# A change to a kernel

A Trainium2 kernel in raw Bass. Each change is traced through the code before it is run; then its result is given, and at the end why.

## The inputs

From the reference program:

~~~python
D_MODEL = 1024
BATCH = 1
SEQ = 1024
DEPTH = 1
DEC_BATCH = 8
DEC_SEQ = 4
PAST_LEN = 8192
PAGE_SIZE = 128
PLE_DIM = 256
GDN_WIDTH = D_MODEL // 2
GDN_HEAD_DIM = 128
GDN_HEADS = GDN_WIDTH // GDN_HEAD_DIM
GDN_QKV_DIM = 3 * GDN_WIDTH
GDN_CONV = 4
GDN_CHUNK = 64
SC_WIDTH = D_MODEL - GDN_WIDTH
SC_CONV = 3
D_FF = 4 * D_MODEL
EPS = 1e-6
OFF_QKV = 0
OFF_A = OFF_QKV + GDN_QKV_DIM
OFF_B = OFF_A + GDN_HEADS
OFF_Z = OFF_B + GDN_HEADS
OFF_SC_B = OFF_Z + GDN_WIDTH
OFF_SC_C = OFF_SC_B + SC_WIDTH
OFF_SC_H = OFF_SC_C + SC_WIDTH
IN_DIM = OFF_SC_H + SC_WIDTH
kernel_name = "hymba_gdn_shortconv_decode_step"
_drawn_inputs = setup_inputs
def setup_inputs(seed: int = 0) -> dict:
    key = jax.random.key(seed)
    ks = jax.random.split(key, 24)
    f32 = jnp.float32
    nrm = lambda k_, shape, scale: jax.random.normal(k_, shape, f32) * scale
    gain = lambda k_, shape: 1.0 + 0.02 * jax.random.normal(k_, shape, f32)
    a_init = jax.random.uniform(ks[10], (DEPTH, GDN_HEADS), f32, 1.0, 16.0)
    dt = jnp.exp(jax.random.uniform(ks[11], (DEPTH, GDN_HEADS), f32, np.log(1e-3), np.log(1e-1)))
    return {
        "x_prompt": nrm(ks[0], (BATCH, SEQ, D_MODEL), 1.0),
        "x_sample": nrm(ks[1], (DEC_BATCH, DEC_SEQ, D_MODEL), 1.0),
        "state_gdn_conv": nrm(ks[2], (DEPTH, DEC_BATCH, GDN_CONV - 1, GDN_QKV_DIM), 1.0),
        "state_gdn": nrm(ks[3], (DEPTH, DEC_BATCH, GDN_HEADS, GDN_HEAD_DIM, GDN_HEAD_DIM), 0.3),
        "state_sc_conv": nrm(ks[4], (DEPTH, DEC_BATCH, SC_CONV - 1, SC_WIDTH), 1.0),
        "p_prompt": nrm(ks[5], (DEPTH, BATCH, SEQ, PLE_DIM), 1.0),
        "p_sample": nrm(ks[6], (DEPTH, DEC_BATCH, DEC_SEQ, PLE_DIM), 1.0),
        "norm_mix": gain(ks[7], (DEPTH, D_MODEL)),
        "w_in": nrm(ks[8], (DEPTH, D_MODEL, IN_DIM), D_MODEL ** -0.5),
        "w_conv_qkv": nrm(ks[9], (DEPTH, GDN_CONV, GDN_QKV_DIM), GDN_CONV ** -0.5),
        "a_log": jnp.log(a_init),
        "dt_bias": dt + jnp.log(-jnp.expm1(-dt)),
        "w_gdn_norm": gain(ks[12], (DEPTH, GDN_HEAD_DIM)),
        "w_conv_sc": nrm(ks[13], (DEPTH, SC_CONV, SC_WIDTH), SC_CONV ** -0.5),
        "w_out": nrm(ks[14], (DEPTH, D_MODEL, D_MODEL), D_MODEL ** -0.5),
        "norm_mlp": gain(ks[15], (DEPTH, D_MODEL)),
        "w_up": nrm(ks[16], (DEPTH, D_MODEL, D_FF), D_MODEL ** -0.5),
        "w_down": nrm(ks[17], (DEPTH, D_FF, D_MODEL), D_FF ** -0.5),
        "norm_ple": gain(ks[18], (DEPTH, D_MODEL)),
        "w_ple_gate": nrm(ks[19], (DEPTH, D_MODEL, D_MODEL), D_MODEL ** -0.5),
        "w_ple_proj": nrm(ks[20], (DEPTH, PLE_DIM, D_MODEL), PLE_DIM ** -0.5),
        "norm_f": gain(ks[21], (D_MODEL,)),
    }
def setup_inputs(seed=0):
    import zlib
    import numpy as np
    out = dict(_drawn_inputs(seed))
    spreads = {}
    factors = {'w_gdn_norm': 8.0, 'norm_mlp': 3.749, 'norm_ple': 8.0, 'norm_f': 2.747}
    for name, (base, spread) in spreads.items():
        noise = np.random.default_rng([zlib.crc32(name.encode()), seed]).standard_normal(out[name].shape)
        drawn = base * np.exp(spread * noise) if base else spread * noise
        out[name] = jnp.asarray(drawn.astype(out[name].dtype))
    for name, factor in factors.items():
        out[name] = (out[name] * factor).astype(out[name].dtype)
    return out
~~~

## The kernel

This version passes the check below. Parts that the changes do not touch are left out, as marked.

~~~python
import concourse.bass as bass
from concourse import mybir
from contextlib import ExitStack
P = 128
D = 1024
KD = D // P
TP = 1024
NB = 8
NT = 4
TS = NB * NT
T = TP + TS
TH = T // 3
NTT = TP // P
H = 4
GW = H * P
QKV = 3 * GW
NQ = QKV // P
SCW = D - GW
NSC = SCW // P
CW = 4
SW = 3
PAD = CW - 1
SEG = PAD + NT
PRE = PAD + TP + NB * SEG
CV = PRE - PAD
FF = 4 * D
FC = 4
NFC = FF // P // FC
PLE = 256
KP = PLE // P
EPS = 1e-6
OFF_A = QKV
OFF_Z = OFF_A + 2 * H
OFF_SB = OFF_Z + GW
OFF_SC = OFF_SB + SCW
OFF_SH = OFF_SC + SCW
QSCALE = float(P) ** -0.5
LEVELS = 7
SQUARE = 5
NPAR = NTT + 1
STEPS = (["begin0", "prep_norm0", "prep_kk0", "prep_norm1", "prep_kk1", "prep_x0", "prep_x1"]
         + [f"{w}{x}_{l}" for l in range(1, LEVELS) for w, x in (("y", 0), ("y", 1), ("z", 0), ("z", 1))]
         + [f"{s}{x}" for x in range(2) for s in ("s_in", "s_solve", "s_out", "s_norm")])
BODY_MM = 4 * KD * 9
FILL = {"begin0": 50, "prep_norm0": 38, "prep_norm1": 38, "prep_kk0": 16, "prep_kk1": 21, "prep_x0": 4, "prep_x1": 2,
# ... lines 46 to 50 left out
def fill_range(step):
    at = sum(FILL[s] for s in STEPS[:STEPS.index(step)])
    return at, at + FILL[step]
def thirds_after(step):
    a, b = fill_range(step)
    return [t for t in range(12) if a < 24 * (t + 1) <= b]
class Signals:
    def __init__(self, sem):
# ... lines 59 to 124 left out
        self.at_made = sem("at_made")
        self.x_updated = sem("x_updated")
        self.ktok_made = sem("ktok_made")
        self.r_vec = sem("r_vec")
# ... lines 129 to 183 left out
def trunk(nc, x_p, x_s, st_qkv, st_gdn, st_sc, p_p, p_s, norm_mix, w_in, w_cq, a_log, dt_bias, w_gn, w_cs,
# ... lines 185 to 187 left out
    ALU, ACT = mybir.AluOpType, mybir.ActivationFunctionType
    MUL, ADD, SUB, MAX, MIN = ALU.mult, ALU.add, ALU.subtract, ALU.max, ALU.min
    ds = bass.ds
    z_dram = nc.dram_tensor("z_spill", (H, P, T), f32, kind="Internal").ap()
    y_dram = nc.dram_tensor("ysc_spill", (NSC * P, T), f32, kind="Internal").ap()
# ... lines 193 to 199 left out
    with ctx:
        def sb(name, shape, dt=f32, scope=ctx):
            return scope.enter_context(nc.sbuf_tensor(name, shape, dt))
        def sem(name):
            return ctx.enter_context(nc.semaphore(name))
# ... lines 205 to 251 left out
        S = sb("S", [P, H, P], scope=mixer)
        Tb = [sb(f"Tb{i}", [P, H, P], scope=mixer) for i in range(5)]
        kn = [sb(f"kn{x}", [P, H, P], scope=mixer) for x in range(2)]
        AT = [sb(f"AT{x}", [P, H, P], scope=mixer) for x in range(2)]
        PT = [sb(f"PT{x}", [P, H, P], scope=mixer) for x in range(2)]
        qg = [sb(f"qg{x}", [P, H, P], scope=mixer) for x in range(2)]
        X = [sb(f"X{x}", [P, H, P], scope=mixer) for x in range(2)]
        XT = [sb(f"XT{x}", [P, H, P], scope=mixer) for x in range(2)]
# ... lines 260 to 285 left out
        pg = [ctx.enter_context(nc.psum_tensor(f"pg{i}", [P, 512], f32)) for i in range(3)]
        bk = [ctx.enter_context(nc.psum_tensor(f"bk{i}", [P, 512], f32)) for i in range(5)]
# ... lines 288 to 291 left out
        sm = Signals(sem)
        def at(base, p=0, step=1):
            return base if isinstance(p, int) and p == 0 else p * step + base
        def twelfths(b, p, q):
            return at(12 * b + q, p, 24)
        def cols(n):
            return slice(n * TH, (n + 1) * TH)
        def tokens(t):
            return P if t < NTT else TS
        def heads(ap):
            return ap.rearrange("p (h t) -> p h t", h=H)
        def spread(ap, n):
            return ap[:, :, None].to_broadcast([ap.shape[0], ap.shape[1], n])
        def samples(ap):
            return ap[:, PAD + TP:PRE].rearrange("p (b s) -> p b s", s=SEG)
        def sample_cv(ap):
            return samples(ap)[:, :, 0:NT]
        def flat(ap):
            return ap[:, :, :].rearrange("p h t -> p (h t)")
        SMALL = H * TS
        def hsmall(ap):
            return ap.rearrange("p (h t) -> p h t", h=H)
        U_QKV, U_B, U_OUT = 1, 1 + NQ, 1 + NQ + 16
        U_MLP = U_OUT + KD
        U_PLE = U_MLP + 8 * NFC
        N_UNITS = U_PLE + 10
        def up_unit(c):
            return U_MLP if c == 0 else U_MLP + 4 + 8 * (c - 1)
        def down_unit(c):
            return U_MLP + 8 * (c + 1) if c < NFC - 1 else U_MLP + 8 * NFC - 4
        MLP_ORDER = [("up", 0)]
# ... lines 323 to 326 left out
        LAST_TILES = (range(0, 2), range(2, 5), range(5, NTT + 1))
        def last_product(hf, g):
            return (g // 3, g % 3) if hf == 0 else (g % 4, g // 4)
        WIDE = 2 * P
        CHAIN_ABS, CHAIN_LOG_A, CHAIN_G = 3, 20, 23
        PARAMS = 16 * (6 + CW + SW)
        ZEROED = 5
        STATES_OUT = 16 * (1 + 6 + 2)
        MASKS = 1
# ... lines 336 to 338 left out
            def load_w(b, p, src, kt):
                if b >= 2 or not isinstance(p, int):
                    sp.wait_ge(sm.w_lo_made, at(b - 1, p, 2))
                dst = w_raw[b % 2][:, :, :].rearrange("p (k d) m -> p k (d m)", k=kt)
                sp.dma_start(dst, src).then_inc(raw_in[b % 2], 16)
# ... lines 344 to 354 left out
            def load(dst, src):
                sp.dma_start(dst, src, allow_slow_non_contiguous=True).then_inc(sm.params_in, 16)
# ... lines 357 to 390 left out
            sp.dma_start(XT[1][:, :, TS:2 * TS], y_dram[:, TP:T].rearrange("(h p) t -> p h t", p=P)) \
                .then_inc(sm.zs_loaded, 16)
            for i in range(NSC):
                part = rest if i < NSC - 1 else slice(0, TP)
                sp.dma_start(qkv[:, H + i, part], y_dram[i * P:(i + 1) * P, part]).then_inc(sm.yt_loaded, 16)
            for i in range(H):
                sp.dma_start(qkv[:, 2 * H + i, rest], z_dram[i, :, rest]).then_inc(sm.zt_loaded, 16)
            sp.wait_ge(sm.s_updated, 4 * (NTT + 1))
            sp.dma_start(os_p[0, 0].rearrange("h d e -> d h e"), S[:, :, :]).then_inc(sm.states_out, 16)
            sp.wait_ge(sm.so_copied, 4)
            for i, buf in enumerate((kn[1], AT[1], PT[1])):
                f = slice(i * GW, (i + 1) * GW)
                flat = buf[:, :, :].rearrange("p h t -> p (h t)")
                sp.dma_start(oc_p[0, 0, :, f], flat[0:PAD, :]).then_inc(sm.states_out, 16)
                sp.dma_start(oc_s[0, :, :, f].rearrange("b w f -> (b w) f"),
                             flat[PAD:PAD * (NB + 1), :]).then_inc(sm.states_out, 16)
            flat = qg[1][:, :, :].rearrange("p h t -> p (h t)")
            sp.dma_start(osc_p[0, 0], flat[0:2, :]).then_inc(sm.states_out, 16)
            sp.dma_start(osc_s[0].rearrange("b w f -> (b w) f"), flat[2:2 * (NB + 1), :]) \
                .then_inc(sm.states_out, 16)
            sp.wait_ge(sm.o_made, NTT + 2)
            def load_xcol(x, i):
                f = ds(i * WIDE + x * P, P)
                sp.dma_start(x_col[x][:, 0:NTT, :], x_p[0].rearrange("(t p) d -> p t d", p=P)[:, :, f]) \
                    .then_inc(xcol_in[x], 16)
                sp.dma_start(x_col[x][0:TS, NTT, :], x_s.rearrange("b t d -> (b t) d")[:, f]) \
                    .then_inc(xcol_in[x], 16)
            for x in range(2):
                f = slice(x * P, (x + 1) * P)
                sp.dma_start(x_col[x][:, 0:NTT, :], x_p[0].rearrange("(t p) d -> p t d", p=P)[:, :, f]) \
                    .then_inc(xcol_in[x], 16)
                sp.dma_start(x_col[x][0:TS, NTT, :], x_s.rearrange("b t d -> (b t) d")[:, f]) \
                    .then_inc(xcol_in[x], 16)
            for h in range(H):
                sp.wait_ge(sm.s_out_made, 2 * (h + 1))
                sp.dma_start(os_s[0, :, h, :, :].rearrange("b d e -> d b e"), S_in[:, h, :, :]) \
                    .then_inc(sm.sample_states_out, 16)
            sp.wait_ge(sm.sample_states_out, 16 * H)
            with sp.Fori(1, KD // 2) as i:
                for x in range(2):
                    load_w(U_OUT + x, i, wout_v[:, :, ds(i * WIDE + x * P, P)], KD)
                    sp.wait_ge(sm.xcol_turned, at(x - 1, i, 2))
                    load_xcol(x, i)
            for kind, c in MLP_ORDER:
                if kind == "up":
                    with sp.Fori(0, FC // 2) as i:
                        for x in range(2):
                            load_w(up_unit(c) + x, i, wup_v[:, :, ds(i * WIDE + (c * FC + x) * P, P)], KD)
                else:
                    with sp.Fori(0, 2) as i:
                        for x in range(2):
                            load_w(down_unit(c) + x, i,
                                   wdn_v[:, c * FC:(c + 1) * FC, ds(i * 2 * WIDE + x * WIDE, WIDE)], FC)
            for hf in range(2):
                with sp.Fori(0, 2) as i:
                    for x in range(2):
                        load_w(U_PLE + 5 * hf + x, i,
                               wg_v[:, :, ds(i * WIDE + (4 * hf + x) * P, P)], KD)
                load_w(U_PLE + 5 * hf + 4, 0, wp_v[:, :, hf * 4 * P:(hf + 1) * 4 * P], KP)
                if hf == 0:
                    sp.wait_ge(sm.mm_done, 12 * U_PLE)
                    for t in range(NTT + 1):
                        src = p_p[0, 0, t * P:(t + 1) * P, :] if t < NTT else p_s[0].rearrange("b t d -> (b t) d")
                        sp.dma_start(p_tok[t][0:tokens(t), :], src).then_inc(sm.p_loaded, 16)
            for t in range(NTT + 1):
                sp.wait_ge(sm.y_act, t + 1)
                sp.wait_ge(sm.y_dve, t + 1)
                dst = y_p[0, t * P:(t + 1) * P, :] if t < NTT else y_s.rearrange("b t d -> (b t) d")
                sp.dma_start(dst, y_tok[t % 3][0:tokens(t), :]).then_inc(y_sent[t % 3], 16)
            for i in range(3):
                sp.wait_ge(y_sent[i], 16 * 3)
        @block.tensor
        def _(pe):
            mm, turn = nc.tensor.matmul, nc.tensor.transpose
            def group(b, p, q, s, bank, terms):
                if 12 * b + q - 2 * s > 0:
                    pe.wait_ge(sm.evacuated, twelfths(b, p, q - 2 * s))
                for i, (w, a) in enumerate(terms):
                    last = mm(pg[bank][:, 0:TH], w, a, start=i == 0, stop=i == len(terms) - 1)
                last.then_inc(sm.mm_done, s)
            def panel_ready(b, p):
                pe.wait_ge(sm.w_lo_made, at(b + 1, p, 2))
            def parts(slot, kt, d, hi, lo, n):
                wh = w_hi[slot][:, :, :].rearrange("p (k d) m -> p k d m", k=kt)
                wl = w_lo[slot][:, :, :].rearrange("p (k d) m -> p k d m", k=kt)
                out = []
                for k in range(kt):
                    out += [(wh[:, k, d, :], hi[:, k, cols(n)]), (wh[:, k, d, :], lo[:, k, cols(n)]),
                            (wl[:, k, d, :], hi[:, k, cols(n)])]
                return out
            def unit(b, p, kt, hi, lo, ready=None, banks_out=None, then=None):
                panel_ready(b, p)
                per = KD // kt
                for d in range(per):
                    for n in range(3):
                        if ready is not None and d == 0:
                            pe.wait_ge(*ready(n))
                        if banks_out is not None and d == 0:
                            pe.wait_ge(sm.evacuated, banks_out[n])
                        s = 4 // per
                        group(b, p, (3 * d + n) * s, s, n, parts(b % 2, kt, d, hi, lo, n))
                        if then is not None and d == 0 and n == 1:
                            then()
            pe.wait_ge(sm.consts_made, 3)
            for t in range(NTT + 1):
                n = tokens(t)
                pe.wait_ge(x_loaded[t], 16)
                for hf in range(2):
                    i = 2 * t + hf
                    if i >= 4:
                        pe.wait_ge(sm.xw_made, i - 3)
                    for k in range(4):
                        f = slice((4 * hf + k) * P, (4 * hf + k + 1) * P)
                        last = turn(bk[i % 4][:, k * P:k * P + n], x_tok[t][0:n, f], ident[0:n, 0:n])
                    last.then_inc(sm.x_turned, 1)
                if t in (4, 7):
                    whole = 3 if t == 4 else 6
                    pe.wait_ge(sm.xlo_even, whole)
                    pe.wait_ge(sm.xlo_odd, whole)
                    panel_ready(0, 0)
                    g = (t - 4) // 3
                    group(0, 0, 4 * g, 4, g, parts(0, KD, 0, act_hi, act_lo, g))
            pe.wait_ge(sm.states_in, 32)
            for j in range(NQ):
                turn(bk[4][:, j * 24:(j + 1) * 24], st_in[:, j * P:(j + 1) * P], ident[0:24, 0:24])
            for j in range(NSC):
                last = turn(bk[4][:, 288 + j * 16:288 + (j + 1) * 16], sc_in[:, j * P:(j + 1) * P],
                            ident[0:16, 0:16])
            last.then_inc(sm.st_turned, 1)
            pe.wait_ge(sm.xlo_even, NTT + 1)
            pe.wait_ge(sm.xlo_odd, NTT + 1)
            group(0, 0, 8, 4, 2, parts(0, KD, 0, act_hi, act_lo, 2))
            pe.wait_ge(sm.rdiag_made, 3)
            pe.wait_ge(sm.xw_made, 2 * (NTT + 1))
            mm(bk[0][:, :], ones[:, :], Tb[0][:, :, :], start=True, stop=True)
            mm(bk[1][:, :], ones[:, :], Tb[1][:, :, :], start=True, stop=True)
            mm(bk[2][:, 0:TS], ones[0:TS, :], Tb[2][0:TS, 0, 0:TS], start=True, stop=True) \
                .then_inc(sm.r_spread, 1)
            pe.wait_ge(sm.evacuated, 12)
            pe.wait_ge(sm.r_ready, 3)
            for t in range(NTT + 1):
                last = turn(bk[0][0:tokens(t), t * 8:(t + 1) * 8], cv[0][0:8, t * P:t * P + tokens(t)],
                            ident[0:8, 0:8])
            last.then_inc(sm.ab_turned, 1)
            with pe.Fori(0, NQ // 2) as i:
                for x in range(2):
                    unit(U_QKV + x, i, KD, act_hi, act_lo)
            pe.wait_ge(sm.chain, CHAIN_LOG_A)
            pe.wait_ge(sm.masks_made, MASKS)
            mm(bk[0][:, 0:32], m_inc[:, :], log_a[:, 0:NTT, :], start=True, stop=True)
            mm(bk[0][0:TS, 32:36], m_smp[:, :], log_a[0:TS, NTT, :], start=True, stop=True)
            mm(bk[0][0:TS, 36:40], m_blk[:, :], log_a[0:TS, NTT, :], start=True, stop=True) \
                .then_inc(sm.g_summed, 1)
            with pe.Fori(0, NSC) as j:
                def fill(step):
                    a, b = fill_range(step)
                    for i in range(a, b):
                        m, r = divmod(i, KD * 9)
                        n, r = divmod(r, KD * 3)
                        if r == 0:
                            if n == 0:
                                panel_ready(U_B + m, 2 * j)
                            pe.wait_ge(sm.evacuated, twelfths(U_B + m, 2 * j, 4 * n - 8))
                        k, r = divmod(r, 3)
                        slot = (U_B + m) % 2
                        w = (w_hi, w_hi, w_lo)[r][slot][:, k, :]
                        last = mm(pg[n][:, 0:TH], w, (act_hi, act_lo, act_hi)[r][:, k, cols(n)],
                                  start=k == 0 and r == 0, stop=k == KD - 1 and r == 2)
                        if k == KD - 1 and r == 2:
                            last.then_inc(sm.mm_done, 4)
                def per_head(f):
                    for h in range(H):
                        last = f(h, slice(h * P, (h + 1) * P))
                    return last
                fill("begin0")
                for x in range(2):
                    c1 = 2 * j + x + 1
                    pe.wait_ge(sm.squared, 2 * c1)
                    if x == 0:
                        pe.wait_ge(sm.o_made, 2 * j + 1)
                    else:
                        pe.wait_ge(sm.at_made, 2 * j + 1)
                    mm(bk[0][:, :], ones[:, :], Tb[0][:, :, :], start=True, stop=True)
                    mm(bk[1][:, :], ones[:, :], Tb[1][:, :, :], start=True, stop=True)
                    pe.wait_ge(sm.diag_made, c1)
                    mm(bk[2][:, :], ones[:, :], X[x][:, :, :], start=True, stop=True) \
                        .then_inc(sm.norms_summed, 1)
                    fill(f"prep_norm{x}")
                    pe.wait_ge(sm.qk_made, 2 * c1)
                    per_head(lambda h, s: mm(bk[0][:, s], kn[x][:, h, :], kn[x][:, h, :], start=True, stop=True))
                    per_head(lambda h, s: mm(bk[1][:, s], kn[x][:, h, :], Tb[4][:, h, :], start=True, stop=True)) \
                        .then_inc(sm.kk_made, 1)
                    fill(f"prep_kk{x}")
                for x in range(2):
                    fill(f"prep_x{x}")
                for l in range(1, LEVELS):
                    for x in range(2):
                        n1 = at(2 * (l - 1) + x + 1, j, 12)
                        pe.wait_ge(sm.lt_made, n1)
                        pe.wait_ge(sm.x_copied if l == 1 else sm.x_updated,
                                   at(x + 1, j, 2) if l == 1 else at(4 * (l - 2) + 2 * x + 2, j, 22))
                        per_head(lambda h, s: mm(bk[x][:, s], Tb[2 + x][:, h, :], X[x][:, h, :],
                                                 start=True, stop=True)).then_inc(sm.y_mm, 1)
                        fill(f"y{x}_{l}")
                    for x in range(2):
                        zb, ztb = (bk[2], bk[3]) if x == 0 else (bk[4], bk[1])
                        pe.wait_ge(sm.ycopy_made, at(2 * (l - 1) + x + 1, j, 12))
                        if l < LEVELS - 1:
                            last = per_head(lambda h, s: mm(zb[:, s], XT[x][:, h, :], Tb[x][:, h, :],
                                                            start=True, stop=True))
                        if l >= SQUARE:
                            last = per_head(lambda h, s: mm(ztb[:, s], Tb[x][:, h, :], XT[x][:, h, :],
                                                            start=True, stop=True))
                        last.then_inc(sm.z_mm, 1)
                        fill(f"z{x}_{l}")
                for x in range(2):
                    c1 = 2 * j + x + 1
                    pe.wait_ge(sm.v_staged, c1)
                    pe.wait_ge(sm.x_updated, at(21 + x, j, 22))
                    pe.wait_ge(sm.s_updated, at(4 * x + 4, j, 8))
                    per_head(lambda h, s: turn(bk[4][:, s], kn[x][:, h, :], ident[:, :]))
                    per_head(lambda h, s: turn(bk[3][:, s], X[x][:, h, :], ident[:, :]))
                    per_head(lambda h, s: mm(bk[2][:, s], kn[x][:, h, :], S[:, h, :], start=True, stop=True)) \
                        .then_inc(sm.in_mm, 1)
                    fill(f"s_in{x}")
                    pe.wait_ge(sm.r_vec, 4 * c1)
                    if x == 1:
                        pe.wait_ge(sm.o_rs_made, 4 * j + 1)
                    per_head(lambda h, s: mm(bk[0][:, s], XT[x][:, h, :], Tb[0][:, h, :], start=True, stop=True)) \
                        .then_inc(sm.solve_mm, 1)
                    fill(f"s_solve{x}")
                    pe.wait_ge(sm.qg_made, 2 * j + x + 2)
                    pe.wait_ge(sm.vnew_made, c1)
                    pe.wait_ge(sm.ktok_made, c1)
                    pe.wait_ge(sm.o_made, 2 * j + x + 1)
                    def out_head(h, s):
                        mm(bk[1][:, s], S[:, h, :], qg[x][:, h, :], start=True, stop=False)
                        return mm(bk[1][:, s], Tb[1][:, h, :], PT[x][:, h, :], start=False, stop=True)
                    per_head(out_head)
                    per_head(lambda h, s: mm(bk[3][:, s], Tb[2][:, h, :], Tb[1][:, h, :], start=True, stop=True)) \
                        .then_inc(sm.out_mm, 1)
                    fill(f"s_out{x}")
                    pe.wait_ge(sm.o_squared, c1)
                    mm(bk[0][:, :], ones[:, :], Tb[4][:, :, :], start=True, stop=True).then_inc(sm.onorm_mm, 1)
                    fill(f"s_norm{x}")
            small = slice(0, H * TS)
            def hs(h):
                return slice(h * TS, (h + 1) * TS)
            T4 = [b[:, :, :].rearrange("p h t -> p (h t)") for b in Tb]
            knf, ATf, PTf, XTf, Xf = [b[0][:, :, :].rearrange("p h t -> p (h t)") for b in (kn, AT, PT, XT, X)]
            pe.wait_ge(sm.q_act, 2)
            pe.wait_ge(sm.q_dve, 1)
            pe.wait_ge(sm.o_made, NTT + 1)
            mm(bk[0][:, small], ones[:, :], T4[0][:, small], start=True, stop=True)
            mm(bk[1][:, small], ones[:, :], T4[1][:, small], start=True, stop=True)
            mm(bk[2][:, small], ones[0:TS, :], Xf[0:TS, small], start=True, stop=True).then_inc(sm.q_pe, 1)
            pe.wait_ge(sm.q_dve, 3)
            pe.wait_ge(sm.q_act, 6)
            for h in range(H):
                mm(bk[0][0:TS, hs(h)], knf[:, hs(h)], knf[:, hs(h)], start=True, stop=True)
            for h in range(H):
                mm(bk[1][0:TS, hs(h)], knf[:, hs(h)], T4[4][:, hs(h)], start=True, stop=True)
            for h in range(H):
                last = turn(bk[3][0:TS, h * P:(h + 1) * P], knf[:, hs(h)], ident[:, :])
            last.then_inc(sm.q_pe, 1)
            pe.wait_ge(sm.q_pool, 5)
            for h in range(H):
                last = turn(bk[0][0:TS, 256 + h * TS:256 + (h + 1) * TS], XTf[0:TS, hs(h)], ident[0:TS, 0:TS])
            last.then_inc(sm.q_pe, 1)
            pe.wait_ge(sm.q_dve, 7)
            pe.wait_ge(sm.sin_loaded, 16 * H)
            def against_state(h):
                for b in range(NB):
                    c = (h * NB + b) * 8
                    last = mm(bk[4][:, c:c + 8], S_in[:, h, b, :], T4[0][:, c:c + 8], start=True, stop=True)
                return last
            against_state(0)
            pe.wait_ge(sm.q_act, 9)
            for h in range(H):
                last = mm(bk[1][0:TS, 256 + h * TS:256 + (h + 1) * TS], T4[2][0:TS, hs(h)], Xf[0:TS, hs(h)],
                          start=True, stop=True)
            last.then_inc(sm.q_pe, 1)
            against_state(1)
            pe.wait_ge(sm.q_act, 10)
            for h in range(H):
                last = mm(bk[2][0:TS, hs(h)], T4[3][0:TS, hs(h)], XTf[0:TS, hs(h)], start=True, stop=True)
            last.then_inc(sm.q_pe, 1)
            against_state(2)
            against_state(3).then_inc(sm.q_pe, 1)
            pe.wait_ge(sm.q_dve, 8)
            for h in range(H):
                last = turn(bk[0][0:TS, h * P:(h + 1) * P], T4[1][:, hs(h)], ident[:, :])
            last.then_inc(sm.q_pe, 1)
            pe.wait_ge(sm.mix_lo, H)
            pe.wait_ge(sm.mix_y_lo, NSC)
            panel_ready(U_OUT, 0)
            group(U_OUT, 0, 0, 4, 0, parts(U_OUT % 2, KD, 0, act_hi, act_lo, 0))
            pe.wait_ge(sm.q_dve, 9)
            pe.wait_ge(sm.q_act, 11)
            for h in range(H):
                last = mm(bk[2][0:TS, h * P:(h + 1) * P], XTf[0:TS, hs(h)], T4[3][0:TS, h * P:(h + 1) * P],
                          start=True, stop=True)
            last.then_inc(sm.q_pe, 1)
            pe.wait_ge(sm.q_dve, 10)
            for h in range(H):
                last = mm(bk[1][:, hs(h)], T4[2][0:TS, h * P:(h + 1) * P], PTf[0:TS, hs(h)], start=True, stop=True)
            last.then_inc(sm.q_pe, 1)
            group(U_OUT, 0, 4, 4, 1, parts(U_OUT % 2, KD, 0, act_hi, act_lo, 1))
            pe.wait_ge(sm.q_act, 12)
            mm(bk[0][:, small], ones[:, :], T4[4][:, small], start=True, stop=True).then_inc(sm.onorm_mm, 1)
            def state_product(i):
                pe.wait_ge(sm.q_pool, 6 + i)
                if i >= 4:
                    pe.wait_ge(sm.s_out_made, i - 3)
                mm(bk[i % 4][:, :], T4[0][0:TS, i // 2 * P:(i // 2 + 1) * P], by_seq[i % 4][0:TS, :, :],
                   start=True, stop=True).then_inc(sm.q_pe, 1)
            by_seq = (AT[0], X[0], X[1], Tb[3])
            pe.wait_ge(sm.q_dve, 11)
            pe.wait_ge(sm.q_act, 13)
            for i in range(3):
                state_product(i)
            for i in range(NQ):
                if i % 4 == 0 and i > 0:
                    pe.wait_ge(sm.so_copied, i // 4)
                last = turn(bk[3][0:27, (i % 4) * P:(i % 4 + 1) * P], st_O[:, i, :], ident[:, :])
                if i % 4 == 3:
                    last.then_inc(sm.so_turned, 1)
            pe.wait_ge(sm.so_copied, 3)
            for i in range(NSC):
                last = turn(bk[3][0:18, i * P:(i + 1) * P], sc_O[:, i, :], ident[:, :])
            last.then_inc(sm.so_turned, 1)
            pe.wait_ge(sm.mix_lo, H + 1)
            pe.wait_ge(sm.mix_y_lo, NSC + 1)
            group(U_OUT, 0, 8, 4, 2, parts(U_OUT % 2, KD, 0, act_hi, act_lo, 2))
            pe.wait_ge(sm.so_copied, 4)
            for i in range(3, 2 * H):
                state_product(i)
            pieces = [[(0, 0, 128, 0), (1, 0, 128, 128), (2, 0, 96, 256)],
                      [(2, 96, 128, 0), (3, 0, 128, 32), (4, 0, 128, 160), (5, 0, 64, 288)],
                      [(5, 64, 128, 0), (6, 0, 128, 64), (7, 0, 128, 192), (8, 0, 32, 320)]]
            def out_unit(x, i):
                b = U_OUT + x
                panel_ready(b, i)
                for n in range(3):
                    if not isinstance(i, int) or x > 0:
                        group(b, i, 4 * n, 4, n, parts(b % 2, KD, 0, act_hi, act_lo, n))
                    pe.wait_ge(sm.consts_made, 3)
                    pe.wait_ge(xcol_in[x], at(32, i, 32))
                    for t, a, e, c in pieces[n]:
                        last = turn(bk[n][:, c:c + e - a], x_col[x][a:e, t, :], ident[a:e, a:e])
                    last.then_inc(sm.xcol_turned if n == 2 else sm.xcol_turned3, 1)
            pe.wait_ge(sm.s_out_made, 2 * H)
            for x in range(2):
                out_unit(x, 0)
            with pe.Fori(1, KD // 2) as i:
                for x in range(2):
                    out_unit(x, i)
            def sum_squares():
                for n in range(3):
                    last = mm(bk[n][:, 0:TH], ones[:, :], ssq[:, cols(n)], start=True, stop=True)
                last.then_inc(sm.rms_mm, 1)
            def mlp_sums():
                pe.wait_ge(sm.ssq_added, 2 + 3 * KD)
                pe.wait_ge(sm.evacuated, 12 * U_MLP)
                sum_squares()
            def p_turns():
                pe.wait_ge(sm.p_loaded, 16 * (NTT + 1))
                pe.wait_ge(sm.rms_ready, 6)
                for k in range(KP):
                    for t in range(NTT):
                        turn(bk[2 * k + t // 4][:, (t % 4) * P:(t % 4 + 1) * P],
                             p_tok[t][:, k * P:(k + 1) * P], ident[:, :])
                for k in range(KP):
                    last = turn(bk[4][:, k * TS:(k + 1) * TS], p_tok[NTT][0:TS, k * P:(k + 1) * P],
                                ident[0:TS, 0:TS])
                last.then_inc(sm.p_turned, 1)
            def ple_sums():
                pe.wait_ge(sm.ssq_added, 2 + 6 * KD)
                sum_squares()
            for kind, c in MLP_ORDER:
                u = up_unit(c) if kind == "up" else down_unit(c)
                if kind == "up" and c == 0:
                    for i in range(FC // 2):
                        for x in range(2):
                            unit(u + x, i, KD, act_hi, act_lo, lambda n: (sm.split_lo, KD * (n + 1)),
                                 then=mlp_sums if i == x == 0 else None)
                elif kind == "up":
                    pe.wait_ge(sm.evacuated, 12 * u - 2)
                    with pe.Fori(0, FC // 2) as i:
                        for x in range(2):
                            unit(u + x, i, KD, act_hi, act_lo, lambda n: (sm.split_lo, KD * (n + 1)))
                else:
                    with pe.Fori(0, 2) as i:
                        for x in range(2):
                            unit(u + x, i, FC, u_hi[c % 2], u_lo[c % 2],
                                 lambda n: (sm.u_lo_made, 2 + 3 * FC * (c + 1)))
            for hf in range(2):
                u = U_PLE + 5 * hf
                for i in range(2):
                    for x in range(2):
                        unit(u + x, i, KD, act_hi, act_lo, lambda n: (sm.split_lo, 3 * KD + KD * (n + 1)),
                             banks_out=[12 * u - (2, 1)[hf] * (2 - n) for n in range(3)] if i == x == 0 else None,
                             then={(0, 0, 0): ple_sums, (0, 1, 1): p_turns}.get((hf, i, x)))
                if hf == 0:
                    unit(u + 4, 0, KP, p_hi, p_lo, lambda n: (sm.p_lo_made, 6))
            def last_norm(third):
                pe.wait_ge(sm.ssq_added, 2 + 6 * KD + 12 + 4 * (third + 1))
                if third > 0:
# ... lines 799 to 823 left out
        def _(act):
            def op(out, in_, func, **kw):
                return nc.scalar.activation(out, in_, func, **kw)
            def split_w(b, p):
                if b >= 2:
                    act.wait_ge(sm.mm_done, twelfths(b - 1, p, 0))
                act.wait_ge(raw_in[b % 2], at(16 * (b // 2 + 1), p, 16))
                act.wait_ge(sm.consts_made, 3)
                op(w_hi[b % 2][:, :, :], w_raw[b % 2][:, :, :], ACT.Copy).then_inc(sm.w_hi_made, 1)
            def unit_done(b, p):
                if b + 2 + (2 * p if isinstance(p, int) else 0) < N_UNITS:
                    split_w(b + 2, p)
# ... lines 836 to 892 left out
                def chunk_cols(x):
                    return ds(j * 2 * P + x * P, P)
                def squares(x):
                    op(Tb[0][:, :, :], qkv[:, 0:H, chunk_cols(x)], ACT.Square).then_inc(sm.squared, 1)
                    op(Tb[1][:, :, :], qkv[:, H:2 * H, chunk_cols(x)], ACT.Square).then_inc(sm.squared, 1)
                def norm_root(x):
                    act.wait_ge(sm.o_rs_made, at(2 * x + 1, j, 4))
                    act.wait_ge(sm.consts_made, 3)
                    op(Tb[4][:, :, :], Tb[4][:, :, :], ACT.Exp, scale=-0.5).then_inc(sm.o_rs_made, 1)
# ... lines 902 to 951 left out
            F = [flat(b) for b in Tb]
# ... lines 953 to 996 left out
            def rms(scale_count):
                act.wait_ge(sm.rms_mm, scale_count)
                for n in range(3):
                    op(r_b[:, cols(n)], bk[n][:, 0:TH], ACT.Ln, scale=1.0 / D, bias=eps[:, 0:1]) \
                        .then_inc(sm.rms_log, 1)
                for n in range(3):
                    act.wait_ge(sm.rms_log, 3 * scale_count)
                    op(r_b[:, cols(n)], r_b[:, cols(n)], ACT.Exp, scale=-0.5).then_inc(sm.rms_ready, 1)
            def split_x(gain, n):
                for k in range(KD):
                    op(act_hi[:, k, cols(n)], xres[:, k, cols(n)], ACT.Copy, scale=gain[:, k:k + 1]) \
                        .then_inc(sm.split_hi, 1)
# ... lines 1009 to 1015 left out
                    def residual(n):
                        act.wait_ge(sm.xcol_turned if n == 2 else sm.xcol_turned3,
                                    at(x + 1, i, 2) if n == 2 else at(2 * x + n + 1, i, 4))
                        act.wait_ge(sm.consts_made, 3)
                        op(xres[:, ds(2 * i + x, 1), cols(n)].rearrange("p a t -> p (a t)"), bk[n][:, 0:TH],
                           ACT.Copy).then_inc(sm.xr_copied, 1)
# ... lines 1022 to 1097 left out
            def p_high():
                act.wait_ge(sm.p_turned, 1)
                for k in range(KP):
                    for i in range(2):
                        op(p_hi[:, k, i * 512:(i + 1) * 512], bk[2 * k + i][:, :], ACT.Copy) \
                            .then_inc(sm.p_hi_made, 1)
                for k in range(KP):
                    op(p_hi[:, k, TP:T], bk[4][:, k * TS:(k + 1) * TS], ACT.Copy).then_inc(sm.p_hi_made, 1)
            for hf in range(2):
                u = U_PLE + 5 * hf
                def gates(i):
                    for x in range(2):
                        for n in range(3):
                            act.wait_ge(sm.evacuated, twelfths(u + x, i, 4 * n + 4))
                            act.wait_ge(sm.consts_made, 3)
                            op(gate[:, ds(2 * i + x, 1), cols(n)].rearrange("p a t -> p (a t)"),
                               tm[(3 * x + n) % 2][:, :], ACT.Sigmoid).then_inc(sm.gate_made, 1)
                            if (hf, i, x, n) == (0, 1, 1, 1):
                                p_high()
                        unit_done(u + x, i)
# ... lines 1118 to 1134 left out
        def _(dve):
            tt, ts_, stt = nc.vector.tensor_tensor, nc.vector.tensor_scalar, nc.vector.scalar_tensor_tensor
            def split_w(b, p):
                dve.wait_ge(sm.w_hi_made, at(b + 1, p, 2))
                tt(w_lo[b % 2][:, :, :], w_raw[b % 2][:, :, :], w_hi[b % 2][:, :, :].bitcast(f32), SUB) \
                    .then_inc(sm.w_lo_made, 1)
            def unit_done(b, p):
                if b + 2 + (2 * p if isinstance(p, int) else 0) < N_UNITS:
                    split_w(b + 2, p)
            def product_ready(b, p, q):
                dve.wait_ge(sm.mm_done, twelfths(b, p, q))
            steps = [0]
            def link(ins):
                steps[0] += 1
                ins.then_inc(sm.chain, 1)
                dve.wait_ge(sm.chain, steps[0])
# ... lines 1151 to 1201 left out
            def to_columns(buf, n, b, p, inc):
                a = n * TH
                e = min(a + TH, TP)
                last = tt(buf[:, PAD + a:PAD + e], pg[n][:, 0:e - a], r_b[:, a:e], MUL)
                if n == 2:
                    last = tt(samples(buf)[:, :, PAD:SEG], pg[n][:, e - a:TH].rearrange("p (b t) -> p b t", t=NT),
                              r_b[:, TP:T].rearrange("p (b t) -> p b t", t=NT), MUL)
                last.then_inc(sm.evacuated, inc)
# ... lines 1210 to 1220 left out
                    def tap(w):
                        return cq_w[:, j, w:w + 1].rearrange("p a w -> p (a w)")
# ... lines 1223 to 1233 left out
            def chunk(ap, c):
                return ap[:, c, :].rearrange("p a h -> p (a h)")
# ... lines 1236 to 1262 left out
            with dve.Fori(0, NSC) as j:
                def diagonal(x):
                    tt(X[x][:, :, :], ident[:, None, :].to_broadcast([P, H, P]),
                       spread(chunk(g_tok, ds(2 * j + x, 1)), P), MUL).then_inc(sm.diag_made, 1)
                def normed_output(x):
                    dve.wait_ge(sm.o_rs_made, at(2 * x + 2, j, 4))
                    tt(qkv[:, 0:H, ds(j * 2 * P + x * P, P)], heads(bk[1]), Tb[4][:, :, :], MUL) \
                        .then_inc(sm.o_made, 1)
                diagonal(0)
                for step in STEPS:
# ... lines 1273 to 1301 left out
                    elif step[0] == "z":
# ... lines 1303 to 1307 left out
                        if l > 1:
                            dve.wait_ge(sm.x_updated, at(4 * (l - 2) + 2 * x + 2, j, 22))
                        if l < LEVELS - 1:
                            tt(X[x][:, :, :], X[x][:, :, :], heads(zb), SUB).then_inc(sm.x_updated, 1)
                        if l < SQUARE:
                            dve.wait_ge(sm.x_updated, at(4 * (l - 1) + 2 * x + 1, j, 22))
                            nc.vector.transpose(flat(XT[x]), flat(X[x])).then_inc(sm.x_updated, 1)
                        else:
                            tt(XT[x][:, :, :], XT[x][:, :, :], heads(ztb), SUB).then_inc(sm.x_updated, 1)
                    elif step.startswith("s_in"):
                        dve.wait_ge(sm.in_mm, c1)
# ... lines 1319 to 1338 left out
            F = [flat(b) for b in Tb]
# ... lines 1340 to 1359 left out
            def by_sequence(ap):
                return ap.rearrange("p (hb t) -> p hb t", t=NT)
# ... lines 1362 to 1402 left out
            def split_x(gain, n, count):
                for k in range(KD):
                    dve.wait_ge(sm.split_hi, count + KD * n + k + 1)
                    stt(act_lo[:, k, cols(n)], xres[:, k, cols(n)], gain[:, k:k + 1],
                        act_hi[:, k, cols(n)].bitcast(f32), MUL, SUB).then_inc(sm.split_lo, 1)
            def rows(ap):
                return ap.rearrange("p a t -> p (a t)")
            def out_pair(i):
                for x in range(2):
                    b = U_OUT + x
                    for n in range(3):
                        product_ready(b, i, 4 * n + 4)
                        dve.wait_ge(sm.xr_copied, at(3 * x + n + 1, i, 6))
                        x_t = rows(xres[:, ds(2 * i + x, 1), cols(n)])
                        tt(x_t, x_t, pg[n][:, 0:TH], ADD).then_inc(sm.evacuated, 4)
                        if isinstance(i, int) and x == 1:
                            split_x(n_mlp, n, 0)
                    unit_done(b, i)
# ... lines 1421 to 1444 left out
                    def down_pair(i):
                        for x in range(2):
                            for g in range(6):
                                product_ready(u + x, i, 2 * g + 2)
                                x_t = rows(xres[:, ds(4 * i + 2 * x + g // 3, 1), cols(g % 3)])
                                tt(x_t, x_t, pg[g % 3][:, 0:TH], ADD).then_inc(sm.evacuated, 2)
                                if c == NFC - 1 and i == x == 1 and g >= 3:
                                    split_x(n_ple, g - 3, 3 * KD)
                            unit_done(u + x, i)
# ... lines 1454 to 1472 left out
            def p_low():
                for k in range(KP):
                    for i in range(2):
                        dve.wait_ge(sm.p_hi_made, 2 * k + i + 1)
                        tt(p_lo[:, k, i * 512:(i + 1) * 512], bk[2 * k + i][:, :],
                           p_hi[:, k, i * 512:(i + 1) * 512].bitcast(f32), SUB).then_inc(sm.p_lo_made, 1)
                for k in range(KP):
                    dve.wait_ge(sm.p_hi_made, 3 * KP)
                    tt(p_lo[:, k, TP:T], bk[4][:, k * TS:(k + 1) * TS], p_hi[:, k, TP:T].bitcast(f32), SUB) \
                        .then_inc(sm.p_lo_made, 1)
            for hf in range(2):
                u = U_PLE + 5 * hf
                def gates(i):
                    for x in range(2):
                        for n in range(3):
                            g = 3 * x + n
                            if hf == 0:
                                dve.wait_ge(sm.rms_ready, 3 + n + 1)
                            product_ready(u + x, i, 4 * n + 4)
                            dve.wait_ge(sm.gate_made, at(12 * hf + g + 1, i, 6))
                            tt(tm[g % 2][:, :], pg[n][:, 0:TH], r_b[:, cols(n)], MUL).then_inc(sm.evacuated, 4)
                            if (hf, i, x, n) == (0, 1, 1, 1):
                                p_low()
                        unit_done(u + x, i)
# ... lines 1497 to 1546 left out
            def keep(ap, base, pattern, mult):
                pool.wait_ge(sm.made, made[0])
                nc.gpsimd.affine_select(out=ap, in_=ap, compare_op=ALU.is_ge, fill=0.0, base=base,
                                        pattern=pattern, channel_multiplier=mult).then_inc(sm.made, 1)
                made[0] += 1
# ... lines 1552 to 1568 left out
            def sequences(ap, n):
                return ap.rearrange("p a (b w) -> p (a b) w", w=n)
# ... lines 1571 to 1629 left out
            def all_heads(m):
                return m[:, None, :].to_broadcast([P, H, P])
# ... lines 1632 to 1636 left out
                    def level(l):
                        tt(Tb[2 + x][:, :, :], AT[x][:, :, :], all_heads(m_lev[l]), MUL).then_inc(sm.lt_made, 1)
# ... lines 1639 to 1667 left out
            def small(ap):
                return hsmall(ap[0:TS, 0:SMALL])
            def small_mask(m):
                return m[0:TS, None, 0:TS].to_broadcast([TS, H, TS])
# ... lines 1672 to 1694 left out
            def zero_sums():
                nc.gpsimd.memset(ssq[:, :], 0.0).then_inc(sm.ssq_zeroed, 1)
            def add_squares(g, base, i=0, step=0, third=None):
                n = g % 3 if third is None else third
                pool.wait_ge(sm.sq_made, at(base + g + 1, i, step))
                tt(ssq[:, cols(n)], ssq[:, cols(n)], sq[g % 2][:, :], ADD).then_inc(sm.ssq_added, 1)
# ... lines 1701 to 1716 left out
def kernel(**inputs):
# ... lines 1718 to 1727 left out
    for name in names:
# ... lines 1729 to 1732 left out
        args.append(nc.dram_tensor(f"in_{name}", a.shape, mybir.dt.float32, kind="ExternalInput").ap())
    for i, shape in enumerate(outs):
        args.append(nc.dram_tensor(f"out_{i}", shape, mybir.dt.float32, kind="ExternalOutput").ap())
# ... lines 1736 to 1739 left out
~~~

## The check

Each version is built for the chip and then run in the instruction-level simulator with its race detector on. The run must end, and the outputs must be finite and agree with the reference within bounds. A version can fail by a data race, a semaphore race, a deadlock, NaN or inf, wrong values, a read of memory that it has not written, or a refusal by the build. The simulator fills memory that was never written with NaN and refuses most reads of bytes that still belong to an earlier tile.

## Change 1, to the kernel above

~~~diff
--- before.py
+++ after.py
@@ -588,13 +588,15 @@
                         n1 = at(2 * (l - 1) + x + 1, j, 12)
                         pe.wait_ge(sm.lt_made, n1)
                         pe.wait_ge(sm.x_copied if l == 1 else sm.x_updated,
-                                   at(x + 1, j, 2) if l == 1 else at(4 * (l - 2) + 2 * x + 2, j, 22))
+                                   at(x + 1, j, 2) if l == 1 else at(4 * (l - 2) + 2 * x + 1, j, 22))
                         per_head(lambda h, s: mm(bk[x][:, s], Tb[2 + x][:, h, :], X[x][:, h, :],
                                                  start=True, stop=True)).then_inc(sm.y_mm, 1)
                         fill(f"y{x}_{l}")
                     for x in range(2):
                         zb, ztb = (bk[2], bk[3]) if x == 0 else (bk[4], bk[1])
                         pe.wait_ge(sm.ycopy_made, at(2 * (l - 1) + x + 1, j, 12))
+                        if l > 1:
+                            pe.wait_ge(sm.x_updated, at(4 * (l - 2) + 2 * x + 2, j, 22))
                         if l < LEVELS - 1:
                             last = per_head(lambda h, s: mm(zb[:, s], XT[x][:, h, :], Tb[x][:, h, :],
                                                             start=True, stop=True))
~~~

### Trace

1. The diff, hunk by hunk.
 - First edit, PE stream, `y` matmuls: the `sm.x_updated` threshold for l > 1 falls from `4*(l-2)+2*x+2` to `4*(l-2)+2*x+1`. The matmuls read `Tb[2+x]` and `X[x]` and write `bk[x]`.
 - Second edit, PE stream, `z` matmuls: for l > 1 a new wait on `sm.x_updated` at `4*(l-2)+2*x+2`, after the `ycopy_made` wait. These read `XT[x]` and `Tb[x]` and write `zb` (`bk[2]`/`bk[4]`) and `ztb` (`bk[3]`/`bk[1]`).

2. What the counts mean. In each `z` step DVE increments `x_updated` once for `tt(X[x]..., X[x]..., heads(zb), SUB)` when l < 6. It increments again for `nc.vector.transpose(flat(XT[x]), flat(X[x]))` when l < 5, or for `tt(XT[x]..., XT[x]..., heads(ztb), SUB)` when l is 5 or 6. Levels 1 to 5 give 4 each, level 6 gives 2, total 22, which matches the stride. Within level l-1 the order is X0 = 4(l-2)+1, XT0 = +2, X1 = +3, XT1 = +4. So the old `y` wait covered both X and XT; the new one covers X only.

3. Is `X[x]` ready for `y`? At j=0, l=2: `y0` waits 1 (X0 of level 1) and `y1` waits 3 (X1). At l=4: 9 and 11. At j=3, l=6: 66+17=83 and 66+19=85. Each is exactly the X update consumed. The DVE transpose that may still run only reads `X[x]`, as `y` does. This closes.

4. Is `XT[x]` ready for `z`? `z` reads `XT[x]` as a stationary or moving operand. At l=2 the new waits are 2 and 4; at l=6 they are 18 and 20. They follow the XT write of the preceding level, and they precede both matmul groups. At l=1 no XT update by this chain is due, and the `x_copied` path is unaltered. This closes.

5. Can the added waits stall? PE waits in the order 17, 19, 18, 20 for l=6. All are produced by level 5 `z` steps on DVE, whose `z_mm` was already issued on PE. Nothing in that chain needs a level 6 matmul. No cycle appears.

6. Did the old wait also protect a bank? `y` writes `bk[x]`. For x=0 that is `bk[0]`, which is neither `zb` nor `ztb`. For x=1 it is `bk[1]`, and `zb, ztb = (bk[2], bk[3]) if x == 0 else (bk[4], bk[1])` makes it `ztb` of x=1. With `SQUARE = 5`, levels 2 to 5 of `y1` follow levels 1 to 4, where no `ztb` is used and DVE transposes from SBUF. Those close.

7. Level 6, x=1, j=0. At level 5, `z1` writes `bk[1]` by `mm(ztb[:, s], Tb[x]..., XT[x]...)`. DVE then does X1 -= `bk[4]` (count 19) and afterwards XT1 -= `heads(bk[1])` (count 20). PE at `y1_6` now waits only for 19, and `per_head(... mm(bk[x][:, s], ...))` with start=True overwrites `bk[1]`. Count 20 is waited for only later, before `z1_6`. The read of `bk[1]` and the overwrite are left unordered by `x_updated`.

8. Does another wait order them? `lt_made` at 12 comes from Pool forming `Tb[3]` from `AT[1]` and a mask; the lines showing its own waits are partly left out, but its operands do not involve `bk[1]` or `XT[1]`. `ycopy_made` comes after `y` in PE order. The fill in `y0_6` can wait for `evacuated`, but only for a product three thirds back, whose last matmul lies 48 matmuls before the new third. The visible FILL entries sum to 169 of `BODY_MM = 288`, leaving 119 for 32 steps. The fills of `z1_5` and `y0_6` would need to reach about 48 for such an evacuation to come after the XT1 update. The exact numbers are left out, yet that is improbable.

9. What the hazard is on the machine. The Trainium skill's PSUM page says that TensorE writing a bank while VectorE reads it in the same quadrant is a collision, and that a semaphore guard must be kept per bank and quadrant. Here the same bytes are hit, in all four quadrants, and at every j (threshold 85 at j=3). DVE starts its `bk[1]` read right after count 19, just when PE is released.

10. Weighing. Data readiness for X and XT is sound and no deadlock arises. The remaining fault is the lost write-after-read protection of `bk[1]` between DVE's level 5 XT1 update and PE's `y1_6`. It is met in the first pair of chunks, before any wrong value reaches an output. The forecast is a data race reported on `bk[1]`.

Verdict before the run: it fails with a data race (chance of passing: 4 in 100).

### Result

The version failed with a data race.

~~~text
PsumBankConflict: PSUM bank conflict (core 0): PE WRITE(bk1) and the earlier DVE READ(bk1) both use PSUM bank 4, partitions 0-31, and nothing orders them: the earlier instruction is DVE instruction #225 and engine PE is only synchronized with DVE instructions through #224.
Prior Instruction I-9492 : DVE TensorTensor out=[dt.float32@XT1_set:[[512, 128], [1, 512]]] in=[dt.float32@XT1_set:[[512, 128], [1, 512]], dt.float32@bk1_set:[[512, 128], [1, 512]]] op=AluOpType.subtract  update:S[x_updated]++1
Current Instruction I-1651 :  PE Matmult wait:S[x_updated]>=R[PE_tmp_1648] out=[dt.float32@bk1_set:[[512, 128], [1, 128]]] in=[dt.float32@X1_set:[[512, 128], [1, 128]], dt.float32@Tb3_set:[[512, 128], [1, 128]]] start_tensor_calc=True stop_tensor_calc=True tile_size=(128, 128) tile_position=(0, 0) 
~~~

## Trying a fix

Step 7 found this fault: DVE instruction #225 is the `XT1` subtraction reading `bk1`, and PE is ordered only through #224. `y1_6` must wait for 20, not 19, because it overwrites `ztb`; the other `y` waits can keep the lowered threshold.

~~~diff
--- before.py
+++ after.py
@@ -589,5 +589,6 @@
                         pe.wait_ge(sm.lt_made, n1)
                         pe.wait_ge(sm.x_copied if l == 1 else sm.x_updated,
-                                   at(x + 1, j, 2) if l == 1 else at(4 * (l - 2) + 2 * x + 1, j, 22))
+                                   at(x + 1, j, 2) if l == 1
+                                   else at(4 * (l - 2) + 2 * x + 1 + int(x == 1 and l > SQUARE), j, 22))
                         per_head(lambda h, s: mm(bk[x][:, s], Tb[2 + x][:, h, :], X[x][:, h, :],
                                                  start=True, stop=True)).then_inc(sm.y_mm, 1)
~~~

Only x = 1, l = 6 changes, to 20 + 22j, so the `bk[1]` read completes before `y1_6` overwrites it. For levels 2 to 5 the preceding level uses no `ztb`, and `bk[0]` is never one. The count is produced by level 5 and needs no level 6 matmul, so no deadlock follows. A second fault could hide only in left-out waits that relied on the former thresholds; that risk is small. Chance of passing: 93 in 100.

The patched version passed the check.

The run confirms that one raised threshold clears the check; the patched version was not run on a chip. It cures the fault: `y1_6` waits for the last reader of the bank that it overwrites. It gives up the overlap of `y1_6` with the XT1 update and keeps the early waits elsewhere. With it, the added `z` waits at level 6 are already met and harmless.

## Why change 1 failed

The deciding rule is in the Trainium skill's PSUM page: VectorE reading and TensorE writing one bank and quadrant must be ordered. Before the change, the `y1_6` threshold, 4*4 + 2 + 2 = 20, did this, although it looked like a wait for `X[x]` and `XT[x]` alone.

A run on a chip could go wrong if the two accesses overlap in time: the page describes `PSUM_COLLISION` with wrong data for the reader.

The trace in hindsight. The forecast was right, and step 7 decided it. Recounting gives the same values: 85 at j = 3 is 66 + 19, the visible fills sum to 169, and 288 - 169 = 119 is left for 32 steps. Step 8 rested partly on left-out FILL values and Pool lines and called another ordering only improbable; the message settles that doubt. Step 6 limited the fault to level 6, which the patched version's `l > SQUARE` matches, and its pass bears that out.

To carry over. When a wait is lowered to cover only the operand that a matmul reads, check which other engine last read or wrote the PSUM bank and quadrants that the matmul writes, at each loop level where that bank has a second use.
